# A change to a kernel

A Trainium2 kernel in Tile for eight cores. Each change is traced through the code before it is run; then its result is given, and at the end why.

## The inputs

From the reference program:

~~~python
D_MODEL = 2048
BATCH = 1
SEQ = 256
DEPTH = 1
SSD_HEADS = 32
SSD_HEAD_DIM = 64
SSD_WIDTH = SSD_HEADS * SSD_HEAD_DIM
SSD_GROUPS = 8
SSD_STATE = 128
SSD_CONV = 4
SSD_CHUNK = 128
SSD_XBC = SSD_WIDTH + 2 * SSD_GROUPS * SSD_STATE
SSD_NORM_EPS = 1e-5
S5_GROUP_CH = 16
S5_GROUPS = 64
S5_WIDTH = S5_GROUPS * S5_GROUP_CH
S5_STATE = 64
RWKV_HEADS = 16
RWKV_HEAD_DIM = 64
RWKV_WIDTH = RWKV_HEADS * RWKV_HEAD_DIM
RWKV_LORA = 64
RWKV_LNX_EPS = 64e-5
N_BRANCHES = 3
COL_SIZES = (SSD_WIDTH, SSD_XBC, SSD_HEADS, S5_WIDTH, S5_WIDTH, 4 * RWKV_WIDTH, RWKV_LORA, RWKV_LORA, N_BRANCHES * D_MODEL)
IN_COLS = sum(COL_SIZES)
DEEPNORM_ALPHA = (2 * DEPTH) ** 0.25
DEEPNORM_BETA = (8 * DEPTH) ** -0.25
LN_EPS = 1e-5
kernel_name = 'hybrid_ssd_s5_rwkv7_gated_deepnorm'
~~~

The reference program's inputs, by name, type and shape, before any split over the cores:

~~~text
x: bfloat16 [1, 256, 2048]
w_in: bfloat16 [1, 2048, 18592]
ssd_conv_w: bfloat16 [1, 4, 4096]
ssd_conv_b: bfloat16 [1, 4096]
ssd_dt_bias: bfloat16 [1, 32]
ssd_a_log: bfloat16 [1, 32]
ssd_d: bfloat16 [1, 32]
ssd_norm_w: bfloat16 [1, 2048]
s5_lambda_re: bfloat16 [1, 64, 64]
s5_lambda_im: bfloat16 [1, 64, 64]
s5_log_dt: bfloat16 [1, 64]
s5_b_re: bfloat16 [1, 64, 64, 16]
s5_b_im: bfloat16 [1, 64, 64, 16]
s5_c_re: bfloat16 [1, 64, 16, 64]
s5_c_im: bfloat16 [1, 64, 16, 64]
s5_d: bfloat16 [1, 1024]
s5_w_glu: bfloat16 [1, 1024, 1024]
s5_b_glu: bfloat16 [1, 1024]
rwkv_mu: bfloat16 [1, 4, 1024]
rwkv_mu_lora: bfloat16 [1, 2, 64]
rwkv_w0: bfloat16 [1, 1024]
rwkv_w2: bfloat16 [1, 64, 1024]
rwkv_a0: bfloat16 [1, 1024]
rwkv_a2: bfloat16 [1, 64, 1024]
rwkv_k_k: bfloat16 [1, 1024]
rwkv_k_a: bfloat16 [1, 1024]
rwkv_r_k: bfloat16 [1, 16, 64]
rwkv_lnx_w: bfloat16 [1, 1024]
rwkv_lnx_b: bfloat16 [1, 1024]
gate_b: bfloat16 [1, 3, 2048]
w_branch_a: bfloat16 [1, 2048, 2048]
w_branch_b: bfloat16 [1, 1024, 2048]
w_branch_c: bfloat16 [1, 1024, 2048]
w_out: bfloat16 [1, 2048, 2048]
ln_g: bfloat16 [1, 2048]
ln_b: bfloat16 [1, 2048]
~~~

## The kernel

This version passes the check below. Parts that the changes do not touch are left out, as marked.

~~~python
import numpy as np
import ml_dtypes
from concourse import mybir
import concourse.bass as bass
BF = mybir.dt.bfloat16
F32 = mybir.dt.float32
ACT = mybir.ActivationFunctionType
ALU = mybir.AluOpType
ADD, MUL, SUB, MAX, MIN, POW = ALU.add, ALU.mult, ALU.subtract, ALU.max, ALU.min, ALU.pow
OFF_Z, OFF_X, OFF_B, OFF_C, OFF_DT = 0, 2048, 4096, 5120, 6144
OFF_U, OFF_ZB, OFF_R, OFF_LORA, OFF_G = 6176, 7200, 8224, 12320, 12448
ALPHA = 2.0 ** 0.25
ORDER = "lora dt k masks v u r x B C rz z zb glu g0 g1 g2 a0 a1 b0 c0 o0 o1 xsl"
NW4 = 14
WARM = 14
ALL = ("core_a", "core_b", "hbm")
def input_shard_spec():
    return {
        "ssd_dt_bias": (None, ALL), "ssd_a_log": (None, ALL), "ssd_d": (None, ALL),
        "ssd_norm_w": (None, ALL),
        "s5_lambda_re": (None, ALL, None), "s5_lambda_im": (None, ALL, None), "s5_log_dt": (None, ALL),
        "s5_b_re": (None, ALL, None, None), "s5_b_im": (None, ALL, None, None),
        "s5_c_re": (None, ALL, None, None), "s5_c_im": (None, ALL, None, None),
        "s5_d": (None, ALL), "s5_w_glu": (None, None, ALL), "s5_b_glu": (None, ALL),
        "rwkv_mu": (None, None, ALL), "rwkv_w0": (None, ALL), "rwkv_w2": (None, None, ALL),
        "rwkv_a0": (None, ALL), "rwkv_a2": (None, None, ALL), "rwkv_k_k": (None, ALL),
        "rwkv_k_a": (None, ALL), "rwkv_r_k": (None, ALL, None),
        "rwkv_lnx_w": (None, ALL), "rwkv_lnx_b": (None, ALL),
        "gate_b": (None, None, ALL),
        "w_branch_a": (None, None, ALL), "w_branch_b": (None, None, ALL), "w_branch_c": (None, None, ALL),
        "w_out": (None, None, ALL), "ln_g": (None, ALL), "ln_b": (None, ALL),
    }
def _masks():
    i = np.arange(128)[:, None]
    j = np.arange(128)[None, :]
    b64 = (i // 64) == (j // 64)
    b8 = (i // 8) == (j // 8)
    m = {}
    m["ident"] = i == j
    m["m8T"] = b8 & (i < j)
    m["m8"] = b8 & (j < i)
    m["mpp"] = b64 & ~b8 & (j < i)
    m["sT"] = b64 & (i < j)
    m["iT"] = b64 & (i <= j)
    m["tri"] = i <= j
    m["ones"] = np.ones((128, 128))
    m["strict"] = i > j
    m["b64"] = b64
    m["iota"] = np.broadcast_to(np.arange(256), (128, 256))
    g8 = np.arange(8)[None, None, :]
    m["bsel"] = (g8 == 2 * np.arange(4)[None, :, None] + (np.arange(128) // 64)[:, None, None]).reshape(128, 32)
    m["hsel"] = np.stack([np.arange(128) < 64, np.arange(128) >= 64], axis=1)
    names = list(m)
    at = dict(zip(names, np.cumsum([0] + [m[n].shape[1] for n in names])))
    at["end"] = sum(m[n].shape[1] for n in names)
    return at, {n: m[n].shape[1] for n in names}, np.concatenate([m[n].astype(np.float32) for n in names], axis=1).astype(ml_dtypes.bfloat16)
class _Rec:
    HOP = {"TT": 0, "TV": 197, "TS": 197, "VV": 127, "VS": 128, "VT": 176, "SV": 142, "ST": 163, "SS": 130, "VG": 155}
    @staticmethod
    def hop(a, e):
        return 0.0 if a["dma"] else _Rec.HOP.get(a["eng"] + e, 160)
    SETS = {"Tanh": 0, "Sin": 1, "Ln": 2}
    def __init__(self, tc, nc):
        self.tc, self.nc = tc, nc
        self.nodes, self.acc, self.tags, self.uses = [], {}, {}, {}
        self.caps, self.open = {}, None
        self.v, self.s, self.g, self.t, self.sp = (
            _Eng(self, e, n) for e, n in ((nc.vector, "V"), (nc.scalar, "S"), (nc.gpsimd, "G"),
                                          (nc.tensor, "T"), (nc.sync, "P")))
    def tile(self, t, tag, bufs):
        name = t[:].tensor.name
        self.tags[name] = tag
        self.caps[tag] = bufs
        self.acc[name] = []
        return t
    def box(self, ap):
        name = ap.tensor.name
        if name not in self.acc:
            return None
        dims = ap.ap
        row, npart = dims[0]
        row = max(row, 1)
        p0, f0 = ap.offset // row, ap.offset % row
        f1 = f0 + sum((n - 1) * abs(st) for st, n in dims[1:]) + 1
        return name, p0, p0 + npart, f0, f1
    def add(self, eng, fn, reads, writes, dur, dma=0, wide=0, aset=None, after=()):
        nid = len(self.nodes)
        nd = dict(id=nid, eng=eng, fns=[fn], dur=dur, dma=dma, lat=wide, aset=aset, deps=set(after), tiles=set(), alt=None, acc=None, stop=False, cols=[])
        self.nodes.append(nd)
        self.touch(nd, reads, writes)
        return nd
    def either(self, first, second, op, *a, **k):
        getattr(first, op)(*a, **k)
        nd = self.nodes[-1]
        d = second.cost(op, a, k)
        nd["alt"] = {first.n: (nd["dur"], nd["fns"][0]), second.n: (d, lambda: getattr(second.real, op)(*a, **k))}
    def copy(self, out, in_):
        self.v.tensor_copy(out, in_)
        nd = self.nodes[-1]
        d = self.s.cost("copy", (out, in_), {})
        nd["alt"] = {"V": (nd["dur"], nd["fns"][0]), "S": (d, lambda: self.nc.scalar.copy(out, in_))}
    def touch(self, nd, reads, writes):
        nid = nd["id"]
        for lst, wr in ((reads, False), (writes, True)):
            for ap in lst:
                b = self.box(ap)
                if b is None:
                    continue
                nd["tiles"].add(b[0])
                for oid, ob, ow in self.acc[b[0]]:
                    if oid != nid and (wr or ow) and ob[1] < b[2] and b[1] < ob[2] and ob[3] < b[4] and b[3] < ob[4]:
                        nd["deps"].add(oid)
        for lst, wr in ((reads, False), (writes, True)):
            for ap in lst:
                b = self.box(ap)
                if b is not None:
                    self.acc[b[0]].append((nid, b, wr))
    def emit(self, engines):
        nodes = self.nodes
        n = len(nodes)
        succ = [[] for _ in nodes]
        for nd in nodes:
            for d in nd["deps"]:
                succ[d].append(nd["id"])
            for t in nd["tiles"]:
                self.uses.setdefault(t, set()).add(nd["id"])
        prio = [0.0] * n
        for i in range(n - 1, -1, -1):
            nd = nodes[i]
            prio[i] = nd["dur"] + nd["dma"] + nd["lat"] + max((prio[j] + self.hop(nd, nodes[j]["eng"]) for j in succ[i]), default=0.0)
        fifo = {e: [nd["id"] for nd in nodes if nd["eng"] == e and nd["dma"] and not nd["lat"]] for e in "PSG"}
        pos = {i: (e, k) for e in fifo for k, i in enumerate(fifo[e])}
        nxt = {e: 0 for e in fifo}
# ... lines 134 to 139 left out
        phase = 7866 % tick
        def cycle(t):
            k = int((t + phase) // tick)
            if k not in warm:
                warm[k] = cols.get(k - 1, 0.0) >= full
            return (0.8334 if not warm[k] else 0.513 if warm.get(k - 1) else 0.4167)
        def pe(t, nd):
            for c, rows, mult in nd["cols"]:
                cols_ = c * rows / 128.0
                for _ in range(mult):
                    d = max(27.0, c * cycle(t) + 1.0)
                    k = int((t + d + phase) // tick)
                    cols[k] = cols.get(k, 0.0) + cols_
                    t += d
            return t
        aset = None
        dmaq = 0.0
        lanes = {"H": [0.0] * 8, "W": [0.0] * 8}
        lane = {"H": 0, "W": 0}
        slots = {t: [0.0] * c for t, c in self.caps.items()}
        live, remaining = set(), {t: len(u) for t, u in self.uses.items()}
        last = {}
        cand = {e: set() for e in "VSGTP"}
        for nd in nodes:
            if not left[nd["id"]]:
                for e in nd["alt"] or nd["eng"]:
                    cand[e].add(nd["id"])
        order = []
        held, done = {}, set()
        def start(i, e):
            nd = nodes[i]
            st = max(clock[e], ready[i])
            if nd["alt"]:
                mine = st + nd["alt"][e][0]
                for o, (d, _) in nd["alt"].items():
                    if o != e and max(clock[o], ready[i]) + d < mine:
                        return None
            if i in pos:
                e, k = pos[i]
                if nxt[e] != k:
                    return None
                q = "W" if e == "G" else "H"
                st = max(st, lanes[q][lane[q]])
            need = {}
            for t in nd["tiles"]:
                if t not in live:
                    need[self.tags[t]] = need.get(self.tags[t], 0) + 1
            for tag, c in need.items():
                if len(slots[tag]) < c:
                    return None
                st = max(st, sorted(slots[tag])[c - 1])
            return st
        while len(done) < n:
            best = None
            for e in "VSGTP":
                lst = [(start(i, e), i) for i in cand[e]]
                lst = [x for x in lst if x[0] is not None]
                if not lst:
                    continue
                t0 = min(x[0] for x in lst) + (60 if e != "T" else 30)
                pick = max((x for x in lst if x[0] <= t0),
                           key=lambda x: prio[x[1]] + (1e6 if nodes[x[1]]["aset"] else 0))
                if best is None or pick[0] < best[0]:
                    best = pick + (e,)
            assert best is not None, "no instruction can be scheduled"
            st, i, e = best
            nd = nodes[i]
            for c in cand.values():
                c.discard(i)
            if nd["alt"]:
                nd["eng"] = e
                nd["dur"], fn = nd["alt"][e]
                nd["fns"] = [fn]
            for t in nd["tiles"]:
                if t not in live:
                    live.add(t)
                    sl = slots[self.tags[t]]
                    sl.sort()
                    sl.pop(0)
            dur = nd["dur"]
            if nd["aset"] is not None and nd["aset"] != aset:
                aset = nd["aset"]
                dur += 1283
            if e == "T":
                fill = 0
                while held and fill < 40:
                    t = clock["T"]
                    d = 256 * cycle(t) + 1.0
                    if t + d > st - 60 or cols.get(int((t + phase) // tick), 0.0) > full + 200:
                        break
                    order.append(lambda o=held[max(held)]: self.filler(o))
                    clock["T"] = pe(t, dict(cols=[(256, 128, 1)]))
                    fill += 1
                dur = pe(st, nd) - st
                if nd["acc"] is not None:
                    held[nd["acc"][0]] = nd["acc"][1]
                    if nd["stop"]:
                        del held[nd["acc"][0]]
            clock[e] = st + dur
            end = clock[e]
            if nd["lat"]:
                dmaq = max(dmaq, st + 500) + nd["dma"]
                end = dmaq + nd["lat"]
            elif nd["dma"]:
                nxt[e] += 1
                dmaq = max(dmaq, st + (1050 if e != "G" else 1700)) + nd["dma"]
                end = dmaq + 920
                q = "W" if e == "G" else "H"
                lanes[q][lane[q]] = end
                lane[q] = (lane[q] + 1) % 8
            fin[i] = end
            for t in nd["tiles"]:
                remaining[t] -= 1
                last[t] = max(last.get(t, 0.0), end)
                if not remaining[t]:
                    slots[self.tags[t]].append(last[t] + 160)
            order.append(i)
            done.add(i)
            for j in succ[i]:
                left[j] -= 1
                ready[j] = max(ready[j], end + self.hop(nd, nodes[j]["eng"]))
                if not left[j]:
                    for c in nodes[j]["alt"] or nodes[j]["eng"]:
                        cand[c].add(j)
        self.span = max(fin)
        print("SPAN", self.span)
        with self.tc.manual_schedule(engines=engines):
            for i in order:
                for fn in ([i] if callable(i) else nodes[i]["fns"]):
                    fn()
class _Eng:
    def __init__(self, rec, real, name):
        self.rec, self.real, self.n = rec, real, name
    def __getattr__(self, op):
        rec, real, n = self.rec, self.real, self.n
        def call(*a, **k):
            isap = lambda x: hasattr(x, "tensor") and hasattr(x, "ap")
            aps = [x for x in a if isap(x)] + [x for q, x in k.items() if q != "out" and isap(x)]
            out = k["out"] if "out" in k else aps.pop(0)
            fn = lambda: getattr(real, op)(*a, **k)
            size = int(np.prod(out.shape[1:]))
            if op == "dma_start":
                return rec.add(n, fn, aps, [out], 400.0 if n != "G" else 500.0, dma=dma_ns(out))
            if n == "T":
                f32 = any(x.dtype == F32 for x in aps)
                dur = max(27.0, size * 0.51) * (4 if f32 else 1)
                cl = (size, aps[0].shape[0], 4 if f32 else 1)
                b = rec.box(out)
                o = rec.open
                if op == "matmul" and not k.get("start", True) and o and o[1] == b and o[0]["id"] == len(rec.nodes) - 1 \
                        and not (b[0].startswith("pj") and len(o[0]["fns"]) >= 4):
                    o[0]["fns"].append(fn)
                    o[0]["dur"] += dur
                    rec.touch(o[0], aps, [out])
                    nd = o[0]
                else:
                    nd = rec.add(n, fn, aps, [out], dur)
                    rec.open = (nd, b)
                nd["cols"].append(cl)
                if b[0].startswith("pj"):
                    nd["acc"], nd["stop"] = (b[0], out), k["stop"]
                return None
            f = a[2] if op == "activation" and len(a) > 2 else k.get("func")
            st = rec.SETS.get(getattr(f, "name", str(f)).split(".")[-1]) if n == "S" and f is not None else None
            return rec.add(n, fn, aps, [out], self.cost(op, a, k), aset=st)
        return call
    def cost(self, op, a, k):
        isap = lambda x: hasattr(x, "tensor") and hasattr(x, "ap")
        aps = [x for x in a if isap(x)] + [x for q, x in k.items() if isap(x)]
        psum_src = any(x.tensor.name.split("_")[0] in ("pj", "rw", "ms") for x in aps)
        allbf = all(x.dtype == BF for x in aps)
        insz = max(int(np.prod(x.shape[1:])) for x in aps)
        if self.n == "S":
            return 50 + 0.83 * insz + (95 if len(aps) > 2 else 0) + (45 if not psum_src else 0)
        if self.n == "G":
            return 100 + 2.0 * insz
        if op == "tensor_tensor_scan":
            c = 2.1
        elif op == "reciprocal":
            c = 8.0
        elif psum_src:
            c = 1.04
        elif op in ("tensor_copy", "tensor_scalar"):
            c = 0.27 if allbf else 0.53
        elif op == "tensor_tensor":
            c = 0.53 if allbf else 1.04
        else:
            c = 1.04
        return 68 + c * insz
def dma_ns(out):
    return max(2.0, out.nbytes() / 337.0) if hasattr(out, "nbytes") else 2.0
def kernel(tc, ins, outs):
    nc = tc.nc
    rec = _Rec(tc, nc)
    V, S, G, T, SP = rec.v, rec.s, rec.g, rec.t, rec.sp
    pid = nc.sync.partition_id()
    pid_a = nc.gpsimd.partition_id()
    m_at, m_w, mk = _masks()
    masks_d = nc.inline_tensor(mk, name="mask_table")
    import contextlib
    with contextlib.ExitStack() as es:
        P1 = es.enter_context(tc.tile_pool(name="p1", bufs=1))
        WP = es.enter_context(tc.tile_pool(name="wp", bufs=1))
        PS = es.enter_context(tc.psum_pool(name="ps", bufs=1))
        TAGS = {}
        for tag, bufs, nms in (
                ("f1", 12, "zbs_r zs2_0_r zs2_1_r ysq2 ir0b ir1b ir2b kinv_y kinv_n yrs_y yrs_n grs_y grs_n x2_0_a x2_1_a B2_a C2_a e_n e_ex kkn kp bv du ys zc xm_f kx_f rx_f vx_f zc_f zbs_th zs2_0_th zs2_1_th x2_0_t x2_1_t B2_t C2_t tw lw cx kf kk0 kinv b2 y2 yrs yn tg grs yf yc0 zct"),
                ("hop", 20, "N8 N8T F FT Q0 S2 S2T Gm GT S4T T8T E ET Qa E2 E2T Qb E4T Qc"),
                ("t2", 7, "dar ysd vr vi ra ra2 sr si mf mf2 hf xal cbk bbk"),
                ("taps", 2, "taps0 taps1 taps2 taps3"),
                ("t4", 2, "rt_a rt_k bu DA")):
            for n in nms.split():
                TAGS[n] = (tag, bufs)
                if tag == "hop":
                    TAGS[n + "_0"] = TAGS[n + "_1"] = (tag, bufs)
        def tl(shape, dt=BF, name="t"):
            if name in TAGS:
                tag, bufs = TAGS[name]
                return rec.tile(P1.tile(shape, dt, name=name, tag=tag, bufs=bufs), tag, bufs)
            return rec.tile(P1.tile(shape, dt, name=name), name, 1)
        def w4(shape, name):
            return rec.tile(WP.tile(shape, BF, name=name, tag="w4", bufs=NW4), "w4", NW4)
        PSB = {"ms": 2, "pj": 3, "rw": 3}
        def psum(kind, shape, dt=F32, bufs=None):
            kind = {"big": "ms", "rh": "rw"}.get(kind, kind)
            return rec.tile(PS.tile(shape, dt, name=kind, tag=kind, bufs=PSB[kind]), kind, PSB[kind])
        big = []
        def load(out, in_, window=3):
            k = len(big)
            ns = out.nbytes() / 337.0
            if in_.ap[-1][1] <= 128:
                ns = max(ns, 22.7 / 16 * out.nbytes() / (2 * in_.ap[-1][1]))
            def fn():
                got = nc.sync.dma_start(out=out, in_=in_)
                done.append(got)
                if len(done) > window:
                    tc.add_manual_dep(got.ins, done[-1 - window].ins.name,
                                      mybir.DependencyInfo(mybir.DependencyClass.Sync, mybir.DependencyReason.DATA),
                                      reason="load window")
            nd = rec.add("P", fn, [], [out], 400.0, dma=ns, after=[big[k - window]] if k >= window else [])
            big.append(nd["id"])
        done = []
        zero = tl([128, 256], name="zero")
        V.memset(zero[:], 0.0)
        rec.filler = lambda o: nc.tensor.matmul(o, zero[:, 0:128], zero[:], start=False, stop=False)
        rst = tl([128, 256], F32, name="rst")
        G.memset(rst[:], 1.0)
        for c in range(4):
            G.memset(rst[:, 64 * c:64 * c + 1], 0.0)
        mt = tl([128, m_at["end"]], name="masks")
        M = {n: mt[:, m_at[n]:m_at[n] + m_w[n]] for n in m_w}
        ident = M["ident"]
        S.dma_start(out=mt[:, 0:128], in_=masks_d[:, 0:128])
        xs_ = []
        for a in range(2):
            t = w4([128, 2048], "x_sb%d" % a)
            load(out=t[:], in_=ins["x"][0][a * 128:(a + 1) * 128, :])
            xs_.append(t)
        st = tl([64, 128], name="stage")
        V.memset(st[:], 0.0)
        cw, cb_ = ins["ssd_conv_w"][0], ins["ssd_conv_b"]
        def row(eng, r0, n, src):
            eng.dma_start(out=st[r0:r0 + n, :], in_=src)
        row(S, 28, 1, ins["rwkv_mu_lora"][0].rearrange("a b -> (a b)").unsqueeze(0))
        for r, nme in ((29, "rwkv_w0"), (30, "rwkv_a0"), (31, "rwkv_k_k")):
            row(S, r, 1, ins[nme][:, :])
        row(S, 24, 4, ins["rwkv_mu"][0])
        stm = tl([3, 128], name="stage_mid")
        st5 = tl([16, 128], name="stage_s5")
        V.memset(st5[:], 0.0)
        ldt2 = tl([4, 2], name="ldt2")
        dd2 = tl([2, 2], name="dd2")
        bre = tl([128, 4, 16], name="bre")
        bim = tl([128, 4, 16], name="bim")
        cre = tl([128, 64], name="cre")
        cim = tl([128, 64], name="cim")
        dtba = tl([128, 2, 4], name="dtba")
        stl = tl([64, 128], name="stage_late")
        V.memset(stl[:], 0.0)
        wl2 = tl([128, 128], name="wl2")
        def rowl(r0, n, src):
            G.dma_start(out=stl[r0:r0 + n, :], in_=src)
        G.dma_start(out=ldt2[:], in_=ins["s5_log_dt"][0].rearrange("(i g) -> i g", g=2))
        G.dma_start(out=st5[0:4, :], in_=ins["s5_lambda_re"][0].rearrange("(i g) p -> i (g p)", g=2))
        G.dma_start(out=st5[4:8, :], in_=ins["s5_lambda_im"][0].rearrange("(i g) p -> i (g p)", g=2))
        G.dma_start(out=dtba[:, 0, :], in_=ins["ssd_dt_bias"][0].partition_broadcast(128))
        G.dma_start(out=dtba[:, 1, :], in_=ins["ssd_a_log"][0].partition_broadcast(128))
        G.dma_start(out=wl2[0:64, :], in_=ins["rwkv_w2"][0])
        G.dma_start(out=wl2[64:128, :], in_=ins["rwkv_a2"][0])
        G.dma_start(out=bre[:], in_=ins["s5_b_re"][0].rearrange("(i g) p h -> (g p) i h", g=2))
        G.dma_start(out=bim[:], in_=ins["s5_b_im"][0].rearrange("(i g) p h -> (g p) i h", g=2))
        G.dma_start(out=cre[:], in_=ins["s5_c_re"][0].rearrange("g h p -> (g h) p"))
        G.dma_start(out=cim[:], in_=ins["s5_c_im"][0].rearrange("g h p -> (g h) p"))
        G.dma_start(out=stm[0:1, :], in_=ins["s5_d"][:, :])
        G.dma_start(out=stm[2:3, :], in_=ins["rwkv_k_a"][:, :])
        G.dma_start(out=stm[1:2, :], in_=ins["rwkv_r_k"][0].rearrange("a b -> (a b)").unsqueeze(0))
        for t in range(2):
            rowl(4 * t, 4, cw[:, bass.ds(pid_a * 256 + t * 128, 128)])
        rowl(8, 4, cw[:, bass.ds(pid_a * 128 + 2048, 128)])
        rowl(12, 4, cw[:, bass.ds(pid_a * 128 + 3072, 128)])
        rowl(16, 2, cb_[0][bass.ds(pid_a * 256, 256)].rearrange("(t c) -> t c", c=128))
        rowl(18, 1, cb_[:, bass.ds(pid_a * 128 + 2048, 128)])
        rowl(19, 1, cb_[:, bass.ds(pid_a * 128 + 3072, 128)])
        G.dma_start(out=dd2[:], in_=ins["ssd_d"][0].rearrange("(i g) -> i g", g=2))
        rowl(20, 2, ins["ssd_norm_w"][0].rearrange("(t c) -> t c", c=128))
        rowl(36, 6, ins["gate_b"][0].rearrange("b (t c) -> (b t) c", c=128))
        for r, nme in ((23, "s5_b_glu"), (34, "rwkv_lnx_w"), (35, "rwkv_lnx_b")):
            rowl(r, 1, ins[nme][:, :])
        lngb = tl([128, 2, 256], name="lngb")
        G.dma_start(out=lngb[:, 0, :], in_=ins["ln_g"][0].partition_broadcast(128))
        G.dma_start(out=lngb[:, 1, :], in_=ins["ln_b"][0].partition_broadcast(128))
        w = ins["w_in"][0]
        def wload(name, off, cols, mult, dyn=True):
            o = pid * mult + off if dyn else off
            n = 2048 // cols if cols >= 128 else 16
            ts = []
            for s in range(16 // min(n, 16)):
                t = w4([128, n, cols], name + str(s)) if cols >= 128 else tl([128, n, cols], name=name)
                load(out=t[:],
                             in_=w[s * n * 128:(s + 1) * n * 128, bass.ds(o, cols)].rearrange("(j p) c -> p j c", p=128))
                ts.append(t)
            return lambda j, c0=0, c1=cols: ts[j // n][:, j % n, c0:c1]
        def wrows(src, nj, name, s0):
            t = w4([128, 8, 256], name + str(s0))
            load(out=t[:], in_=src.rearrange("(j p) c -> p j c", p=128)[:, s0 * 8:(s0 + 1) * 8, :])
            return t
        wglu = tl([128, 8, 128], name="wglu")
        xsl = tl([128, 2, 256], name="xsl")
        W, rows_ = {}, {}
        specs = dict(dt=(OFF_DT, 4, 4), lora=(OFF_LORA, 128, 0), k=(OFF_R + 1024, 128, 128), v=(OFF_R + 2048, 128, 128),
                     u=(OFF_U, 128, 128), r=(OFF_R, 128, 128), x=(OFF_X, 256, 256), B=(OFF_B, 128, 128),
                     C=(OFF_C, 128, 128), rz=(OFF_R + 3072, 128, 128), z=(OFF_Z, 256, 256), zb=(OFF_ZB, 128, 128),
                     g0=(OFF_G, 256, 256), g1=(OFF_G + 2048, 256, 256), g2=(OFF_G + 4096, 256, 256))
        for nme in ORDER.split():
            if nme in specs:
# ... lines 475 to 486 left out
        w_g = [W["g%d" % b] for b in range(3)]
        wbr = {b: (lambda j, c0=0, c1=256, b=b: rows_["%s%d" % (b, j // 8)][:, j % 8, c0:c1]) for b in "abc"}
        wo = lambda j, c0=0, c1=256: rows_["o%d" % (j // 8)][:, j % 8, c0:c1]
        yg_all = tl([128, 8, 256], name="yg_all")
        ya_all = tl([128, 8, 512], name="ya_all")
# ... lines 492 to 497 left out
        cc = es.enter_context(tc.collective(replica_groups=[list(range(8))],
                                            shared_outs=[t[:] for t in shared], sems=10))
        sems = list(cc.sems)
        def bcast(k, mine):
            def fn():
                inc = cc.remote_dma_broadcast_einops(shared[k][:], mine, remote_sem=sems[k], repeat="R p f -> S p R f")
                cc.wait_inc(sems[k], inc, acquire=[shared[k][:]])
            rec.add("G", fn, [mine], [shared[k][:]], 60.0, dma=2.0 + mine.nbytes() / 45.0, wide=370.0)
        LATE = (set(range(24)) - {22}) | {34, 35} | set(range(36, 42))
# ... lines 507 to 513 left out
        MID = {22: 0, 33: 1, 32: 2}
        prmm = tl([128, 3], F32, name="prmm")
        def col(r, n=1):
            if r in S5R:
                return prm5[:, S5R[r]:S5R[r] + n]
            if r in MID:
                return prmm[:, MID[r]:MID[r] + n]
            return (prml if r in LATE else prm)[:, r:r + n]
        dcol = lambda r, n=1: (derl if r >= 9 else der)[:, r:r + n]
        def early_params():
            pst = psum("rw", [128, 64], BF)
            T.transpose(pst[:], st[:], ident[0:64, 0:64])
            V.tensor_copy(prm[:], pst[:])
            V.tensor_scalar(dcol(0, 5), col(24, 5), -1.0, 1.0, MUL, ADD)
            V.tensor_scalar(dcol(5, 2), col(29, 2), 0.5, None, MUL)
        def late_params():
            ps_ = psum("ms", [128, 64], BF, bufs=2)
            T.transpose(ps_[:], stl[:], ident[0:64, 0:64])
            V.tensor_copy(prml[:], ps_[:])
            V.tensor_scalar(dcol(9), col(23), 0.5, None, MUL)
            V.tensor_scalar(dcol(10, 6), col(36, 6), 0.5, None, MUL)
            V.tensor_scalar(dcol(18, 2), col(20, 2), 0.5, None, MUL)
            d2b = tl([2, 2, 64], name="d2b")
            V.tensor_copy(d2b[:], dd2[:].unsqueeze(2).to_broadcast([2, 2, 64]))
            pst2 = psum("big", [128, 2], BF)
            T.transpose(pst2[:], d2b[:].rearrange("p a b -> p (a b)"), ident[0:2, 0:2])
            V.tensor_scalar(derl[:, 16:18], pst2[:], 0.5, None, MUL)
        def mid_params():
            ps_ = psum("big", [128, 4], BF)
            T.transpose(ps_[:, 0:3], stm[:], ident[0:3, 0:3])
            V.tensor_copy(prmm[:], ps_[:, 0:3])
            V.tensor_scalar(der[:, 7:8], col(32), 0.5, None, MUL)
            V.tensor_scalar(der[:, 8:9], col(32), -0.5, 1.0, MUL, ADD)
        def s5_params():
            ps_ = psum("big", [128, 16], BF)
            T.transpose(ps_[:], st5[:], ident[0:16, 0:16])
            V.tensor_copy(prm5[:], ps_[:])
            l2b = tl([4, 2, 64], name="l2b")
            V.tensor_copy(l2b[:], ldt2[:].unsqueeze(2).to_broadcast([4, 2, 64]))
            ps2 = psum("big", [128, 4], BF)
            T.transpose(ps2[:], l2b[:].rearrange("p a b -> p (a b)"), ident[0:4, 0:4])
            V.tensor_copy(pldt[:], ps2[:])
# ... lines 556 to 563 left out
        def proj(wt, ct=0, warm=0):
            p = psum("pj", [128, 256])
            for _ in range(warm):
                T.matmul(p[:], zero[:, 0:128], zero[:], start=True, stop=True)
            for j in range(16):
                T.matmul(p[:], wt(j, ct * 128, ct * 128 + 128), xT[:, j, :], start=(j == 0), stop=(j == 15))
            return p
        def act(out, in_, f=ACT.Identity, **kw):
            return S.activation(out, in_, f, **kw)
        I32 = mybir.dt.int32
        def rsqrt(x, name):
            y = tl(list(x.shape), F32, name=name + "_y")
            t = tl(list(x.shape), F32, name=name + "_n")
            V.tensor_scalar(y[:].bitcast(I32), x.bitcast(I32), 1, None, ALU.logical_shift_right)
            V.tensor_scalar(y[:].bitcast(I32), y[:].bitcast(I32), -1, 0x5f3759df, MUL, ADD)
            for k in range(2):
                V.tensor_tensor(t[:], y[:], y[:], MUL)
                V.scalar_tensor_tensor(t[:], t[:], -0.5, x, MUL, MUL)
                V.scalar_tensor_tensor(x if k else y[:], t[:], 1.5, y[:], ADD, MUL)
        def inv_root(sqs, sel, mul, add, out_kind, lo=None):
# ... lines 584 to 588 left out
            rnm = "ir%d" % len(inv_names)
            inv_names.append(rnm)
            x = tl([128, 2, n], F32, name=rnm)
            if lo:
                V.tensor_scalar(x[:], ps_[:], mul, None, MAX)
            else:
                V.tensor_scalar(x[:], ps_[:], mul, add, MUL, ADD)
            rsqrt(x[:], rnm)
            xb = tl([128, 2, 128], F32, name=rnm + "b")
            V.tensor_copy(xb[:].rearrange("p a (n w) -> p a n w", n=n), x[:].unsqueeze(3).to_broadcast([128, 2, n, 128 // n]))
# ... lines 599 to 605 left out
        def shifted(wt, r, name, dt=BF, warm=0):
            p = proj(wt, warm=warm)
            t = tl([128, 256], F32, name=name + "_f")
            act(t[:], p[:], ACT.Copy, scale=dcol(r - 24))
            o = tl([128, 256], dt, name=name)
            V.scalar_tensor_tensor(o[:, 1:256], p[:, 0:255], col(r), t[:, 1:256], MUL, ADD)
            V.tensor_copy(o[:, 0:1], t[:, 0:1])
            return o
        def silu2(p, name):
            th = tl([128, 256], F32, name=name + "_th")
            act(th[:], p, ACT.Tanh, scale=0.5)
            zr = tl([128, 256], F32, name=name + "_r")
            rec.copy(zr[:], p)
            o = tl([128, 256], F32, name=name)
            V.scalar_tensor_tensor(o[:], th[:], 1.0, zr[:], ADD, MUL)
            return o
        def two(name):
            return [tl([128, 2, 128], name="%s_%d" % (name, h)) for h in range(2)]
        def bc(m, n):
            return m.unsqueeze(1).to_broadcast([128, n, 128])
        def pairp(h, lt, rtile):
            p = psum("rh", [128, 2, 128])
            hs = slice(64 * h, 64 * h + 64)
            for pr in range(2):
                ts = slice(128 * pr, 128 * pr + 128)
                T.matmul(p[:, pr, :], lt[hs, ts], rtile[hs, ts], start=True, stop=True)
            return p
        def tokmaj(src):
            p = psum("rh", [128, 2, 128], BF)
            for pr in range(2):
                T.transpose(p[:, pr, :], src[:, 128 * pr:128 * pr + 128], ident)
            return p
        def hop(terms, name, eng):
            o = two(name)
            pp = psum("rh", [128, 2, 2, 128])
            for h in range(2):
                p = pp[:, h]
                for pr in range(2):
                    for k, (l, r_) in enumerate(terms):
                        T.matmul(p[:, pr, :], ident if l is None else l[h][:, pr, :], r_[h][:, pr, :],
                                 start=(k == 0), stop=(k == len(terms) - 1))
                rec.copy(o[h][:], p)
            return o
# ... lines 649 to 651 left out
        def conv(p, tile, name):
# ... lines 653 to 658 left out
            for k in range(4):
                T.matmul(pc[:], taps[:, k, :], raw[:, k:k + 256], start=(k == 0), stop=(k == 3))
            acc = tl([128, 256], F32, name=name + "_a")
            act(acc[:], pc[:], bias=col(16 + tile))
            th = tl([128, 256], F32, name=name + "_t")
            act(th[:], acc[:], ACT.Tanh, scale=0.5)
            o = tl([128, 256], name=name)
            V.scalar_tensor_tensor(o[:], th[:], 1.0, acc[:], ADD, MUL)
            return o
        pdt = psum("ms", [128, 2, 4], bufs=2)
# ... lines 669 to 686 left out
        DA = tl([128, 2, 2, 4, 128], name="DA")
# ... lines 688 to 696 left out
        for h in range(4):
            p = psum("ms", [128, 384], bufs=2)
            for cols, t, rhs, rest in ((slice(0, 128), 0, M["tri"], False), (slice(128, 256), 0, M["ones"], True),
                                       (slice(256, 384), 1, M["tri"], False)):
                terms = [(DA[:, hl, t, h, :], rhs) for hl in range(2)]
                if rest:
# ... lines 703 to 708 left out
        s5 = tl([128, 24, 4], F32, name="s5p")
        q = lambda k: s5[:, k, :]
        (DT, XX, TH, MAG, MM1, ANG, KK, RR, SN, CS, CM1, SI, LRM1, LI, DEN, QR, QI, T1, T2) = range(19)
        phi = q(19)
# ... lines 713 to 759 left out
        V.tensor_tensor(q(QI), q(T1), q(DEN), MUL)
        xm = shifted(w_lora, 28, "xm", warm=WARM)
        act(xm[0:64, :], xm[0:64, :], ACT.Tanh)
        pw = psum("rw", [128, 256])
# ... lines 764 to 777 left out
        e_n = tl([128, 256], F32, name="e_n")
        ch = lambda t: t.rearrange("p (c l) -> p c l", c=4)
        act(ei[:, :, 1:65], ch(cs[:]), ACT.Exp)
        act(e_n[:], cs[:], ACT.Exp, scale=-1.0)
# ... lines 782 to 825 left out
        BT = tl([128, 2, 4, 128], name="BT")
        CT = tl([128, 2, 4, 128], name="CT")
# ... lines 828 to 882 left out
        GT = hop([(S2, FT), (None, FT)], "GT", V)
# ... lines 884 to 907 left out
        E = hop([(T8T, Npp)], "E", S)
        ET = hop([(Npp, T8T)], "ET", V)
# ... lines 910 to 925 left out
        Qb = hop([(ET, Qa), (None, Qa)], "Qb", S)
        x2.append(conv(proj(w_x, 1), 1, "x2_1"))
        p = psum("ms", [128, 256], bufs=2)
        for i in range(4):
            T.matmul(p[:], CT[:, 0, i, :], xr[:, i, :], start=(i == 0), stop=False)
        for i in range(4):
            T.matmul(p[:], CT[:, 1, i, :], xi[:, i, :], start=False, stop=(i == 3))
        ys = tl([128, 256], F32, name="ys")
        V.tensor_tensor(ys[:], p[:], du[:], ADD)
# ... lines 935 to 947 left out
        for h in range(2):
            p = psum("rh", [128, 2, 128])
            for pr in range(2):
                T.matmul(p[:, pr, :], E4T[h][:, pr, :], Qc[h][:, pr, :], start=True, stop=False)
                T.matmul(p[:, pr, :], ident, Qc[h][:, pr, :], start=False, stop=True)
            rec.copy(Wd[:, :, h, :], p[:, :, 0:64])
            rec.copy(Ud[:, :, h, :], p[:, :, 64:128])
        fl = lambda t, rows, pr: t[rows, pr].rearrange("p a b -> p (a b)")
        MZ = []
        for c2 in range(2):
# ... lines 958 to 960 left out
            for pr in range(n):
                T.matmul(p[:, pr, 0, :], fl(Wd, rows, pr), Bt[rows, pr, :], start=True, stop=True)
                T.matmul(p[:, pr, 1, :], Bt[rows, pr, :], fl(Ud, rows, pr), start=True, stop=False)
                T.matmul(p[:, pr, 1, :], Kt[rows, pr, :], Vt[rows, pr, :], start=False, stop=True)
            o = tl([128, 2, 2, 128], name="MZ%d" % c2)
            V.tensor_tensor(o[:, 0:n].rearrange("p a b c -> p (a b) c"), p[:, 0:n].rearrange("p a b c -> p (a b) c"),
                            bc(M["b64"], 2 * n), MUL)
            MZ.append(o)
        C2 = conv(proj(w_C), 3, "C2")
        Rbar = tl([128, 2, 128], name="Rbar")
# ... lines 971 to 977 left out
        act(s1[:], MZ[0][:, 0, 1, :], ACT.Copy, scale=ei[:, 0, 64:65])
        Sc.append(s1)
        for c in (1, 2):
            p = psum("rw", [128, 128])
            mz = MZ[c % 2]
            T.matmul(p[:], mz[:, c // 2, 0, :], Sc[c][:], start=True, stop=False)
            T.matmul(p[:], ident, Sc[c][:], start=False, stop=False)
            T.matmul(p[:], ident, mz[:, c // 2, 1, :], start=False, stop=True)
            s_ = tl([128, 128], name="S%d" % (c + 1))
            act(s_[:], p[:], ACT.Copy, scale=ei[:, c, 64:65])
            Sc.append(s_)
        cbm = tl([128, 384], name="cbm")
        p = psum("ms", [128, 384], bufs=2)
# ... lines 991 to 1007 left out
        for pr in range(2):
            p = psum("rw", [128, 128])
            for c2 in range(2):
                c, ts = pr * 2 + c2, slice(64 * c2, 64 * c2 + 64)
                for h in range(2):
                    hs = slice(64 * h, 64 * h + 64)
                    T.matmul(p[hs, ts], Ud[:, pr, h, :], RbT[h][:, pr, ts], start=True, stop=False)
                    T.matmul(p[hs, ts], Vt[:, pr, hs], RkT[h][:, pr, ts], start=False, stop=(c == 0))
                    if c:
                        T.matmul(p[hs, ts], Sc[c][:, hs], Rbar[:, pr, ts], start=False, stop=True)
            rec.copy(yb16[:, pr, :], p[:])
            act(yf[:, pr, :], p[:], ACT.Copy)
# ... lines 1020 to 1027 left out
        zs2 = [silu2(proj(w_z, 0)[:], "zs2_0")]
        zs2.append(silu2(proj(w_z, 1)[:], "zs2_1"))
        pbn = psum("rw", [128, 256])
        T.matmul(pbn[:], M["b64"], rk[:], start=True, stop=True)
# ... lines 1032 to 1040 left out
        ysq2 = tl([128, 2, 256], name="ysq2")
        for t in range(2):
            p = psum("ms", [128, 256], bufs=2)
            for h2 in range(2):
                h = 2 * t + h2
                hs = slice(64 * h2, 64 * h2 + 64)
                T.matmul(p[hs, 0:128], xdt[:, 0, h, :], Mm[:, h, 0:128], start=True, stop=True)
                T.matmul(p[hs, 128:256], xdt[:, 0, h, :], Mm[:, h, 128:256], start=True, stop=False)
                T.matmul(p[hs, 128:256], xdt[:, 1, h, :], Mm[:, h, 256:384], start=False, stop=True)
            V.scalar_tensor_tensor(ysd[:, t, :], x2[t][:], dcol(16 + t), p[:], MUL, ADD)
            V.tensor_tensor(ysd[:, t, :], ysd[:, t, :], zs2[t][:], MUL)
            act(ysq2[:, t, :], ysd[:, t, :], ACT.Square)
        yn = tl([128, 256], F32, name="yn")
        V.tensor_tensor(yn[:], yc0[:], yrs[:], MUL)
        V.scalar_tensor_tensor(yn[:], yn[:], col(34), bv[:], MUL, ADD)
        yc_m = tl([128, 256], name="yc_m")
        V.scalar_tensor_tensor(yc_m[:], yn[:], 0.5, zcs[:], MUL, MUL)
        bcast(3, yc_m[:])
        grs = inv_root([ysq2[:, 0, :], ysq2[:, 1, :]], M["ones"][:, 0:1], 1.0 / 1024, 1e-5, "ms")
        ya_m = tl([128, 2, 256], name="ya_m")
        for t in range(2):
            V.scalar_tensor_tensor(ya_m[:, t, :], ysd[:, t, :], dcol(18 + t), grs[:], MUL, MUL)
        bcast(1, ya_m[:].rearrange("p a b -> p (a b)"))
        zbs = silu2(proj(w_zb)[:], "zbs")
        p = psum("ms", [128, 256], bufs=2)
        for j in range(8):
            T.matmul(p[:], wglu[:, j, :], yg_all[:, j, :], start=(j == 0), stop=(j == 7))
        tg = tl([128, 256], F32, name="tg")
        act(tg[:], p[:], ACT.Tanh, scale=0.25, bias=dcol(9))
        V.scalar_tensor_tensor(tg[:], tg[:], 1.0, yg2[:], ADD, MUL)
        yb_m = tl([128, 256], name="yb_m")
        V.scalar_tensor_tensor(yb_m[:], tg[:], 0.125, zbs[:], MUL, MUL)
        bcast(2, yb_m[:])
        gt = tl([128, 3, 2, 256], name="gt")
        for b in range(3):
            for t in range(2):
                act(gt[:, b, t, :], proj(w_g[b], t)[:], ACT.Tanh, scale=0.5, bias=dcol(10 + 2 * b + t))
        mg_m = tl([128, 2, 256], name="mg_m")
        mf = tl([128, 2, 256], F32, name="mf")
        mf2 = tl([128, 2, 256], F32, name="mf2")
        for t in range(2):
            for b, (nme, src, nj) in enumerate((("a", ya_all, 16), ("b", yb_all, 8), ("c", yc_all, 8))):
                p = psum("pj", [128, 256])
                for j in range(nj):
                    rhs = src[:, j // 2, (j % 2) * 256:(j % 2) * 256 + 256] if nj == 16 else src[:, j, :]
                    T.matmul(p[:], wbr[nme](j, t * 128, t * 128 + 128), rhs, start=(j == 0), stop=(j == nj - 1))
                dst = mf if b == 0 else mf2
                V.scalar_tensor_tensor(dst[:, t, :], gt[:, b, t, :], 1.0, p[:], ADD, MUL)
                if b:
                    o = mg_m if b == 2 else mf
                    V.tensor_tensor(o[:, t, :], mf[:, t, :], mf2[:, t, :], ADD)
            bcast((4, 7)[t], mg_m[:, t, :])
        xal = tl([128, 2, 256], F32, name="xal")
        V.tensor_scalar(xal[:], xsl[:], ALPHA, None, MUL)
        AX = mybir.AxisListType.X
        om = tl([128, 2, 256], name="om")
        hf = tl([128, 2, 256], F32, name="hf")
        pw_ = [psum("pj", [128, 256]) for _ in range(2)]
        for t in range(2):
            for a in range(2):
                for j in range(8):
                    T.matmul(pw_[a][:], mg2[t][:, j, a * 128:a * 128 + 128], wo(2 * j + t),
                             start=(t == 0 and j == 0), stop=(t == 1 and j == 7))
        for a in range(2):
            stp = tl([128, 4], name="stp%d" % a)
            hps = stp[:].rearrange("p (s l) -> p s l", s=2)
            bag = tl([128, 2], F32, name="bag%d" % a)
            V.scalar_tensor_tensor(hf[:, a, :], pw_[a][:], 0.5, xal[:, a, :], MUL, ADD)
            bst = tl([128, 6], F32, name="bst%d" % a)
            V.bn_stats(bst[:], hf[:, a, :])
            V.bn_aggr(bag[:], bst[:])
            V.tensor_copy(hps[:, :, 0], bag[:])
            V.tensor_tensor(hps[:, :, 1], bag[:], hps[:, :, 0], SUB)
            bcast((5, 8)[a], stp[:])
            rs4 = st2_[a][:].rearrange("p r (s l) -> p s r l", l=2)
            gst = tl([128, 2, 8], F32, name="gst%d" % a)
            V.tensor_tensor(gst[:], rs4[:, :, :, 0], rs4[:, :, :, 1], ADD)
            mv = tl([128, 2], F32, name="mv%d" % a)
            dm = tl([128, 8], F32, name="dm%d" % a)
            dv = tl([128, 1], F32, name="dv%d" % a)
            V.tensor_reduce(mv[:], gst[:], AX, ADD)
            V.tensor_tensor(dm[:], gst[:, 0, :], gst[:, 0, :], MUL)
            V.tensor_reduce(dv[:], dm[:], AX, ADD)
            nm = tl([128, 1], F32, name="nm%d" % a)
            V.tensor_scalar(nm[:], mv[:, 0:1], -0.125, None, MUL)
            V.tensor_scalar(dv[:], dv[:], mv[:, 1:2], 0.125, ADD, MUL)
            mm = tl([128, 1], F32, name="mm%d" % a)
            V.tensor_tensor(mm[:], nm[:], nm[:], MUL)
            rsd = tl([128, 1], F32, name="rsd%d" % a)
            V.tensor_scalar(rsd[:], dv[:], mm[:], 0.0, SUB, MAX)
            V.tensor_scalar(rsd[:], rsd[:], 1e-5, None, ADD)
            rsqrt(rsd[:], "rsd%d" % a)
            nmr = tl([128, 1], F32, name="nmr%d" % a)
            V.tensor_tensor(nmr[:], nm[:], rsd[:], MUL)
            V.tensor_scalar(hf[:, a, :], hf[:, a, :], rsd[:], nmr[:], MUL, ADD)
            V.tensor_tensor(hf[:, a, :], hf[:, a, :], lngb[:, 0, :], MUL)
            V.tensor_tensor(om[:, a, :], hf[:, a, :], lngb[:, 1, :], ADD)
            bcast((6, 9)[a], om[:, a, :])
            (SP, S)[a].dma_start(out=outs[0][0][a * 128:(a + 1) * 128, :].rearrange("p (r c) -> p r c", r=8), in_=o2[a][:])
        EN = mybir.EngineType
        rec.emit({EN.PE, EN.Activation, EN.DVE, EN.Pool, EN.SP})
~~~

## The check

Each version is built for the chip and then run in the instruction-level simulator with its race detector on. The run must end, and the outputs must be finite and agree with the reference within bounds. A version can fail by a data race, a semaphore race, a deadlock, NaN or inf, wrong values, a read of memory that it has not written, or a refusal by the build. The simulator fills memory that was never written with NaN and refuses most reads of bytes that still belong to an earlier tile. Tile gives a tile its slot at its first write; tiles of one tag take their slots in the order in which the code first writes them, while other ready work may be reordered; a deadlock over slots is found when the kernel is built.

## Change 1, to the kernel above

~~~diff
--- before.py
+++ after.py
@@ -12,7 +12,7 @@
 ALPHA = 2.0 ** 0.25
 ORDER = "lora dt k masks v u r x B C rz z zb glu g0 g1 g2 a0 a1 b0 c0 o0 o1 xsl"
 NW4 = 14
-WARM = 14
+WARM = 10
 ALL = ("core_a", "core_b", "hbm")
 def input_shard_spec():
     return {
@@ -227,13 +227,13 @@
                     d = 256 * cycle(t) + 1.0
                     if t + d > st - 60 or cols.get(int((t + phase) // tick), 0.0) > full + 200:
                         break
-                    order.append(lambda o=held[max(held)]: self.filler(o))
+                    order.append(lambda o=held[max(held)]: self.filler(*o))
                     clock["T"] = pe(t, dict(cols=[(256, 128, 1)]))
                     fill += 1
                 dur = pe(st, nd) - st
                 if nd["acc"] is not None:
-                    held[nd["acc"][0]] = nd["acc"][1]
-                    if nd["stop"]:
+                    held[nd["acc"][0]] = nd["acc"][1:]
+                    if nd["stop"] and not nd["acc"][2]:
                         del held[nd["acc"][0]]
             clock[e] = st + dur
             end = clock[e]
@@ -262,7 +262,7 @@
                     for c in nodes[j]["alt"] or nodes[j]["eng"]:
                         cand[c].add(j)
         self.span = max(fin)
-        print("SPAN", self.span)
+        print("SPAN", self.span); self.order = order
         with self.tc.manual_schedule(engines=engines):
             for i in order:
                 for fn in ([i] if callable(i) else nodes[i]["fns"]):
@@ -297,7 +297,7 @@
                     rec.open = (nd, b)
                 nd["cols"].append(cl)
                 if b[0].startswith("pj"):
-                    nd["acc"], nd["stop"] = (b[0], out), k["stop"]
+                    nd["acc"], nd["stop"] = (b[0], out, k["start"] and k["stop"]), k["stop"]
                 return None
             f = a[2] if op == "activation" and len(a) > 2 else k.get("func")
             st = rec.SETS.get(getattr(f, "name", str(f)).split(".")[-1]) if n == "S" and f is not None else None
@@ -379,9 +379,11 @@
             nd = rec.add("P", fn, [], [out], 400.0, dma=ns, after=[big[k - window]] if k >= window else [])
             big.append(nd["id"])
         done = []
+        mhalf = tl([128, 1], F32, name="mhalf")
+        V.memset(mhalf[:], -0.5)
         zero = tl([128, 256], name="zero")
         V.memset(zero[:], 0.0)
-        rec.filler = lambda o: nc.tensor.matmul(o, zero[:, 0:128], zero[:], start=False, stop=False)
+        rec.filler = lambda o, fresh: nc.tensor.matmul(o, zero[:, 0:128], zero[:], start=fresh, stop=fresh)
         rst = tl([128, 256], F32, name="rst")
         G.memset(rst[:], 1.0)
         for c in range(4):
@@ -1128,8 +1130,7 @@
             V.tensor_tensor(mm[:], nm[:], nm[:], MUL)
             rsd = tl([128, 1], F32, name="rsd%d" % a)
             V.tensor_scalar(rsd[:], dv[:], mm[:], 0.0, SUB, MAX)
-            V.tensor_scalar(rsd[:], rsd[:], 1e-5, None, ADD)
-            rsqrt(rsd[:], "rsd%d" % a)
+            G.tensor_scalar(rsd[:], rsd[:], 1e-5, -0.5, ADD, POW)
             nmr = tl([128, 1], F32, name="nmr%d" % a)
             V.tensor_tensor(nmr[:], nm[:], rsd[:], MUL)
             V.tensor_scalar(hf[:, a, :], hf[:, a, :], rsd[:], nmr[:], MUL, ADD)
~~~

### Trace

1. The diff, hunk by hunk.
 - `WARM = 10`: four fewer warm matmuls in the `xm` projection; PSUM tag `pj`.
 - `emit`: the filler lambda unpacks a tuple; `held` stores `nd["acc"][1:]`; the delete happens only if `nd["stop"] and not nd["acc"][2]`.
 - `self.order = order`: a Python attribute.
 - `_Eng`: `acc` gets a third field, `k["start"] and k["stop"]`.
 - `mhalf`: a new [128,1] F32 SBUF tile, set to -0.5 on VectorE.
 - `rec.filler` takes `(o, fresh)` and passes `start=fresh, stop=fresh`.
 - `rsd`: one VectorE add and the `rsqrt` call become one GpSimd `tensor_scalar` with ADD then POW.

2. Tuple shapes. `acc` is `(b[0], out, flag)`, so `nd["acc"][1:]` is `(out, flag)`. `self.filler(*o)` calls `lambda o, fresh` with exactly these two. The default `o=held[max(held)]` is bound when the lambda is made, so a later change of `held` does not alter it. `k["start"]` must exist on every `pj` matmul: `proj`, the `mg_m` loop and the `pw_` loop all pass `start=`. The arity and keys agree.

3. Warm matmuls by hand. `proj(w_lora, warm=10)` issues ten `T.matmul(p[:], zero..., start=True, stop=True)`. The merge test needs `not k.get("start", True)`, so each is its own node, with `acc = (pj, out, True)` and `stop = True`. After warm 0, `held[pj] = (out, True)`, and the delete is skipped. Warm 5 and warm 9 repeat that. This entry used to vanish after each warm matmul; now fillers may land between them and after the last.

4. Can such a filler destroy the real projection? The real j=0 matmul has `start=True, stop=False`, so it opens a new node. Matmuls j=1 to 3 have start False and merge while `len(o[0]["fns"]) < 4`; the field `acc` ends as `(pj, out, False)`. When this node is picked, the filler loop runs before `held[...] = nd["acc"][1:]`. Fresh fillers therefore precede j=0 in `order`, and afterwards the entry is `(out, False)`. The later nodes j=4..7, 8..11 and 12..15 see fillers with `start=False`, which add zeros. At j=15 `stop` is True and the flag False, so the entry is deleted.

5. Can j=0 overtake a warm matmul and leave a fresh entry standing over real data? All of them write the same box, and `touch` adds a dependency for overlapping writes, so the nodes are ordered warm 0 to 9, then j=0. On the chip, the Trainium skill's TensorE page states that MATMULs start and complete in program order. A fresh filler writes zero into the tile, and j=0 then begins with `first_mm`, which overwrites. The order `order.append` gives is enough here.

6. Can a fresh filler's `first_mm` hit another open group? The PSUM page says it clears the whole 2 KiB bank over the quadrants written. A `pj` tile is [128,256] F32, 1 KiB, padded to a bank, so two live tiles never share one. If another `pj` group is open while the `xm` tile is fresh, `max(held)` selects one tile with its own flag, and the flag travels with its `out`. The other bank stays untouched.

7. Could a genuine one-shot `pj` matmul remain in `held` and be zeroed before it is read? That needs start and stop both True with real data. `proj` has 16 steps, the merge loop 8 or 16, and `pw_` 16 over two values of t; in `pw_`, start holds only at (0,0) and stop only at (1,7). None has both. `conv` uses four taps, k=0 start and k=3 stop, so its flag is False whatever tag `pc` has. Some lines are left out; no verdict is taken from them.

8. Filler operands and lifetime. The filler reads `zero`, written by `V.memset(zero[:], 0.0)`. The warm node that creates the first entry already depends on that memset. `zero` has its own tag with one buffer, so nothing reuses its bytes. The `pj` slot cannot be freed while the entry is fresh, because the 16 real matmuls still count in `remaining`. No reader of that tile exists before j=15, so a fresh filler meets no VectorE or ScalarE access to that bank.

9. Does `mhalf` harm anything? The name is not in `TAGS`, so it gets its own tag and one slot, a few bytes per partition. It is written at once and never read. A write with no reader leaves no stale read behind, and `V.cost` handles one AP of size 1.

10. The new GpSimd instruction: `G.tensor_scalar(rsd[:], rsd[:], 1e-5, -0.5, ADD, POW)`. Both operands are [128,1] F32 in SBUF; the PSUM ban does not arise. The argument order matches the VectorE form `V.tensor_scalar(..., 1.0, 1e-5, MUL, ADD)` style used elsewhere: two scalars, then two ops. `POW` is bound at the top to `ALU.pow`. Whether GpSimd executes pow in this form, the Trainium skill does not say; this is a residual risk, not a shown fault.

11. The value. `rsqrt(x)` with k=1 wrote its last result into `x`, so `rsd` held (var+1e-5)^-0.5 afterwards. The new line leaves the same quantity in `rsd`. Its input is clamped by `SUB, MAX` with 0.0, so the base is at least 1e-5 and pow cannot give NaN or inf; the largest result is about 316. The two removed Newton steps were an approximation, so the values differ only by its small error. The private tiles `rsd0_y`, `rsd0_n`, `rsd1_y` and `rsd1_n` go with the call and nothing printed reads them.

12. Ordering around it. The `call` that `_Eng.__getattr__` returns records read `rsd` and write `rsd`, so the node follows the clamp on VectorE, and `nmr` and the `hf` scaling follow the node. Tile derives semaphores from the accesses. The skill's GPSIMD page warns that consecutive Pool instructions do not order the cores against each other; the neighbours here are broadcasts of `stp` and `om`, not a Pool producer or reader of `rsd`. The element operation stays in each core's own 16 partitions.

13. Could placing it on the Pool queue hang? `bcast` nodes carry `cc.wait_inc`. For a=0, pow needs `bcast(5)`; `bcast(6)` needs `om`, after pow. For a=1 the chain is `bcast(8)`, pow, `bcast(9)`. If pow for a=0 is placed behind `bcast(8)`, that broadcast needs only `stp1`, which does not depend on pow 0. A node is appended to `order` only when its `left` is zero, so each queue's nodes are a slice of one topological order, and the eight cores run the same program. No cycle closes, and no semaphore index or count is changed.

14. New timings change the picks, but `start` still refuses a node unless `slots[tag]` has room, and DMA order is still held by `nxt`. No pool tag's count changes.

15. Weighing. No certain fault was found. The riskiest new access is the fresh filler that zeroes the `xm` accumulator's bank; it is closed by `held[nd["acc"][0]] = nd["acc"][1:]`, which replaces the fresh entry as soon as j=0 is placed. The open doubt is pow on GpSimd, which would show as a refusal by the build. The forecast is a pass.

Verdict before the run: it passes the check (chance of passing: 84 in 100).

### Result

The version was refused by the build.

~~~text
AssertionError: tensor_scalar on nc.gpsimd: op0=add and op1=pow must each be one of bypass, add, subtract, mult, max, min, is_equal, is_gt, is_ge, is_le, is_lt, the Pool engine's TENSOR_SCALAR op set (neuron-cc: NCC_IXCG966 "Instruction engine check failed (Pool)"; a bit-vector op pair is a Vector-engine-only form there, NCC_IBIR766). not_equal and the bit-vector ops run on nc.vector.tensor_scalar; divide, pow, mod and abs_max on neither engine's tensor_scalar
~~~

## Trying a fix

The message refuses `tensor_scalar` on `nc.gpsimd` with op0=add and op1=pow: Pool's list has add but not pow, and it says that pow is on neither engine's `tensor_scalar`. The line is `G.tensor_scalar(rsd[:], rsd[:], 1e-5, -0.5, ADD, POW)`, which the change wrote for a = 0 and 1; steps 10 and 15 raised only a doubt about it. No other printed instruction uses `POW`. Moving the line to `V` would keep the refused op. A repair must leave (var + 1e-5)^-0.5 in `rsd` before `nmr` reads it, using accepted ops. The kernel's `rsqrt` does that with shift, multiply and add, so only this line is replaced; the filler, `WARM` and `mhalf` lines stay.

~~~diff
--- before.py
+++ after.py
@@ -1131,5 +1131,6 @@
             rsd = tl([128, 1], F32, name="rsd%d" % a)
             V.tensor_scalar(rsd[:], dv[:], mm[:], 0.0, SUB, MAX)
-            G.tensor_scalar(rsd[:], rsd[:], 1e-5, -0.5, ADD, POW)
+            V.tensor_scalar(rsd[:], rsd[:], 1e-5, None, ADD)
+            rsqrt(rsd[:], "rsd%d" % a)
             nmr = tl([128, 1], F32, name="nmr%d" % a)
             V.tensor_tensor(nmr[:], nm[:], rsd[:], MUL)
~~~

The refused pow is gone, and the two restored lines passed in the kernel before the change. The four private `rsqrt` tiles return, and `mhalf` adds one small SBUF slot to the earlier total. The remaining risk is what the refusal hid: fresh fillers between and after the ten warm matmuls. They write zeros into a `pj` tile that is still held, before the j=0 matmul starts with `start=True`, so a pass is likely. Chance of passing: 90 in 100.

The patched version passed the check.

The run confirms that the refusal is gone and that the patched version, not run on a chip, meets the bounds. The patch cures the fault for the check. It gives up the change's single power on GpSimd and returns to `rsqrt` on VectorE; `mhalf` is still read by nothing. The filler and `WARM` hunks passed together with it; no run tested either alone.

## Why change 1 failed

The deciding rule is that an ALU op has to be in the set that the builder accepts for that instruction on that engine; a name in `AluOpType` is not enough. The rule comes from the message. Before the change these lines were protected because `rsqrt` forms the inverse root from a shift, multiplies and adds on VectorE, and the printed kernel bound `POW` without using it.

On a chip. The build refuses this version, so no program exists and nothing reaches a chip.

The trace in hindsight. Step 10 went wrong. It quoted the very line, checked operand shapes, memory and argument order, and left the question whether GpSimd executes pow in this form as "a residual risk". Step 15 named the right kind of failure, a refusal by the build, yet still forecast a pass. That `POW` is bound at the top shows only that the op has a name.

Two printed signs called for a closer look at that line. `mhalf`, a [128,1] tile of -0.5, was added and read by nothing, although -0.5 is the very exponent that the new line passes as an immediate. Step 9 saw that it had no reader and asked only whether it did harm. And no `tensor_scalar` printed in the kernel before the change uses `POW`; its printed code computed inverse roots by `rsqrt`.

The tracing of the fillers in steps 4 and 5 is not contradicted by the result; the patched version keeps those lines.

To carry over. When a change brings an ALU op into an instruction or moves it to another engine, check that op against the set allowed for that instruction on that engine: pow is refused in `tensor_scalar` on both GpSimd and VectorE, and an operand tile prepared but never read can be a hint that the line was not written as first meant.
